# A change to a kernel

A Trainium2 kernel in raw Bass. Each change is traced through the code before it is run; then its result is given, and at the end why.

## The inputs

From the reference program:

~~~python
D_MODEL = 2048
BATCH = 1
SEQ = 256
DEPTH = 2
HEAD_DIM = 64
DIFF_HEADS = 8
DIFF_QK = 2 * DIFF_HEADS * HEAD_DIM
DIFF_V_DIM = 2 * HEAD_DIM
DIFF_V = DIFF_HEADS * DIFF_V_DIM
Q_BLOCK = 128
SWA_Q_HEADS = 16
SWA_KV_HEADS = 2
SWA_GROUP = SWA_Q_HEADS // SWA_KV_HEADS
SWA_WINDOW = 128
SWA_BLOCK = 128
SWA_Q = SWA_Q_HEADS * HEAD_DIM
SWA_KV = SWA_KV_HEADS * HEAD_DIM
EVEN_SPLITS = [DIFF_QK, DIFF_QK, DIFF_V, SWA_Q, SWA_KV, SWA_KV]
EVEN_IN = sum(EVEN_SPLITS)
MIX_WIDTH = DIFF_V + SWA_Q
LRU_WIDTH = D_MODEL
LRU_BLOCKS = 8
LRU_BLOCK_DIM = LRU_WIDTH // LRU_BLOCKS
CONV_WIDTH = 4
LRU_C = 8.0
D_FF = 4 * D_MODEL
N_EVEN = (DEPTH + 1) // 2
N_ODD = DEPTH // 2
EPS = 1e-6
DEPTH_2 = 1
ATTN_WIDTH = D_MODEL // 2
SSM_WIDTH = D_MODEL - ATTN_WIDTH
HEAD_DIM_2 = 128
N_HEADS = ATTN_WIDTH // HEAD_DIM_2
ROT_DIM = HEAD_DIM_2 // 4
ROPE_THETA = 500000.0
DILATED_PATTERNS = ((128, 1), (512, 4), (2048, 16))
ATT_BLOCK = 128
SSM_GROUP = 16
SSM_STATE = 64
DT_MIN = 1e-3
def setup_inputs(seed=0):
    out = dict(first_inputs(seed))
    for name, value in second_inputs(seed + 1).items():
        if name != "x":
            out[name + "_2"] = value
    return out
def setup_inputs(seed=0):
    import zlib
    import numpy as np
    out = dict(_drawn_inputs(seed))
    spreads = {}
    factors = {'even_sinks': 3.428,
     'odd_gate_b': 8.0,
     'norm1_g_2': 8.0,
     'a_re_2': 64.0,
     'a_im_2': 57.04,
     'log_dt_2': 64.0,
     'b_re_2': 64.0,
     'b_im_2': 64.0,
     'c_re_2': 64.0,
     'c_im_2': 64.0,
     'b_glu_2': 28.19,
     'norm2_g_2': 7.657,
     'final_g_2': 7.766}
    for name, (base, spread) in spreads.items():
        noise = np.random.default_rng([zlib.crc32(name.encode()), seed]).standard_normal(out[name].shape)
        drawn = base * np.exp(spread * noise) if base else spread * noise
        out[name] = __import__('jax').numpy.asarray(drawn.astype(out[name].dtype))
    for name, factor in factors.items():
        out[name] = (out[name] * factor).astype(out[name].dtype)
    return out
~~~

## The kernel

This version passes the check below. Parts that the changes do not touch are left out, as marked.

~~~python
from collections import namedtuple
from contextlib import ExitStack, contextmanager
import math
import numpy as np
import concourse.bass as bass
from concourse import mybir
F32 = mybir.dt.float32
F32R = mybir.dt.float32r
ALU = mybir.AluOpType
ACT = mybir.ActivationFunctionType
AX_X = mybir.AxisListType.X
P = 128
SEQ = 256
M = SEQ // P
D = 2048
KT = D // P
CH = 512
KU = 2
UNIT = KU * CH
NCH = D // CH
RAW_SLOTS, RING, AHEAD = 6, 5, 3
# ... lines 22 to 26 left out
HALF = SEQ // 2
# ... lines 28 to 37 left out
SEMAPHORES = {
# ... lines 39 to 60 left out
    "half_used": "tensor: the products of a chunk's first token tile are done",
    "half_free_act": "scalar has read a chunk's first token tile out of PSUM",
    "half_free_dve": "vector has read a chunk's first token tile out of PSUM",
    "psum_free_act": "scalar has read a chunk out of its PSUM pair",
    "psum_free_dve": "vector has read a chunk out of its PSUM pair",
# ... lines 66 to 69 left out
    "flip_read": "scalar: the right halves of a chunk that comes out turned are in stg",
    "summed": "vector: the two halves of a chunk that comes out turned are added up, its four banks are free",
    "squared": "scalar: sums of squares of a chunk, or of a token tile of it, are written, tmp is free",
    "tot_ready": "vector: the tokens' sums of squares are added up",
    "root_ready": "scalar: root of the mean square + eps",
    "rs_ready": "vector: its reciprocal, the stage's rms factors",
    "gain_loaded0": "an even chunk of a gain is on all partitions (16 a chunk)",
    "gain_loaded1": "the same for an odd chunk",
    "gain_used": "vector: it is multiplied in",
    "x_ready": "vector: a chunk of the residual stream (of a token tile, in a lead with a norm) is up to date",
    "out_ready_dve": "vector: a chunk of the last two of a token tile is normed",
    "out_ready_act": "scalar: a chunk of the first two",
# ... lines 82 to 88 left out
    "a_probs": "vector: the difference of a pair's probabilities, or 1 / sum with the sink",
    "a_scaled": "scalar: a window item's probabilities times 1 / sum",
    "a_turned": "tensor: the probabilities are turned in PSUM",
    "a_copied": "vector: and copied to SBUF",
    "a_mixed": "tensor: the product with v is in PSUM",
    "a_out": "scalar: and in SBUF",
# ... lines 95 to 99 left out
    "w_hi": "scalar: the hi part of two tiles of the window attention",
    "w_lo": "vector: the lo part",
    "conv_begun": "scalar: the convolution's first tap and its bias",
    "conv_done": "vector: the other taps",
# ... lines 104 to 114 left out
    "b_raw_loaded": "S5's B is in SBUF",
# ... lines 116 to 119 left out
    "c_loaded": "a group's C is in SBUF (64 a group)",
    "b_padded": "gpsimd: a group's B and a B at their places among zeros",
    "b_turned": "tensor: these and C are turned in PSUM",
    "b_copied": "scalar: the turned B and a B are in SBUF",
    "c_copied": "scalar: the turned C is in SBUF",
    "c_scaled": "gpsimd: and C a",
    "k0_ready": "tensor: C B of a group is in PSUM",
    "k0_copied": "scalar: and in SBUF",
    "rot_made": "gpsimd: a group's rotations exp(2 i theta k)",
    "b_stored": "a group's B is in the scratch in DRAM",
    "c_stored": "a group's C is",
# ... lines 131 to 140 stand in the diff
    "scanned": "vector: a group's scans",
    "rot_used": "vector: they are turned forth, the rotations are read",
    "h_ready": "vector: a group's states",
    "y_ready": "tensor: C h of a group is in PSUM",
    "y_read": "vector: y = C h + D u of a group is in u2",
# ... lines 146 to 149 left out
    "y_hi": "scalar: the hi part of two tiles of it",
    "y_lo": "vector: the lo part",
    "gate_ready": "scalar: the tanh of the glu's gate, of two tiles",
    "z_ready": "vector: four times the gate times gelu(y)",
    "z_hi": "scalar: the hi part of two tiles of that",
# ... lines 155 to 161 left out
    "d_copied": "vector: copied to SBUF",
    "d_mixed": "tensor: the product with v, features on the partitions",
# ... lines 164 to 173 left out
Pending = namedtuple("Pending", "kind ps to width")
class Tally:
    def __init__(self):
        self.n, self.turn, self.stride, self.evacuated_by = {}, None, {}, None
    def add(self, name, k=1):
        self.n[name] = self.n.get(name, 0) + k
        return self.at(name)
    def any(self, name, back=0):
        return self.n.get(name, 0) > back
    def at(self, name, back=0):
        value = self.n.get(name, 0) - back
        return value if self.turn is None or not self.stride.get(name) else self.turn * self.stride[name] + value
    @contextmanager
    def loop(self, turn, trips, **stride):
        before = dict(self.n)
# ... lines 189 to 195 left out
def build(nc, i, out):
    x_in = i["x"].rearrange("a (m p) d -> p (a m) d", p=P)
    out_v = out.rearrange("a (m p) d -> p (a m) d", p=P)
    def rows(ap):
        return ap.rearrange("(t p) n -> p t n", p=P)
    w_even_in, w_even_out = rows(i["even_w_in"][0]), rows(i["even_w_out"][0])
    w_odd_in, w_odd_out = rows(i["odd_w_in"][0]), rows(i["odd_w_out"][0])
    w_mlp1 = [rows(i["mlp_w1"][l]) for l in range(2)]
    w_mlp2 = [rows(i["mlp_w2"][l]) for l in range(2)]
    w_gates = i["odd_gate_w"][0].rearrange("g n (t p) e -> p g (n t) e", p=P)
    w_in2, w_glu, w_out2 = rows(i["w_in_2"][0]), rows(i["w_glu_2"][0]), rows(i["w_out_2"][0])
    w_gate2, w_up2, w_down2 = rows(i["w_gate_2"][0]), rows(i["w_up_2"][0]), rows(i["w_down_2"][0])
    with ExitStack() as ctx:
        base = 18688
        K = 1024
        def at(name, offset, shape, dt=F32):
            return nc.alloc_sbuf_tensor_at(name, [P] + shape, dt, offset=base + int(offset * K))
# ... lines 213 to 240 left out
        qk2, v2, u2 = at("qk2", 96, [16, SEQ]), at("v2", 112, [M, 1024]), at("u2", 120, [8, SEQ])
# ... lines 242 to 245 left out
        rot_o, rot_t = at("rot_o", 178, [2, 4, HALF]), at("rot_t", 182, [2, 2, HALF])
        b_pad, b_out = at("b_pad", 184, [4, 4, 32]), at("b_out", 200, [4, P])
        c_in, c_out = at("c_in", 202, [2, 2, 64]), at("c_out", 203, [5, P])
        log_dt = at("log_dt", 191.5, [2])
        rots = [at("rot0", 144, [2, 4, HALF]), at("rot1", 148, [2, 4, HALF])]
        s5_v = at("s5_v", 152, [4, 4 * HALF])
# ... lines 252 to 258 stand in the diff
        assert base + int(205.5 * K) <= 229344
        pair = [ctx.enter_context(nc.psum_tensor(f"pair{k}", [P, M, CH], F32)) for k in range(2)]
        turn_ps = ctx.enter_context(nc.psum_tensor("turn_ps", [P, 4, SEQ], F32))
        misc_ps = ctx.enter_context(nc.psum_tensor("misc_ps", [P, 2, CH], F32))
        scratch_b = nc.dram_tensor("scratch_b", (8, P, 4 * P), F32).ap()
        scratch_c = nc.dram_tensor("scratch_c", (8, P, 5 * P), F32).ap()
        scratch_r = nc.dram_tensor("scratch_r", (8, P, 8 * HALF), F32).ap()
        sems = {name: ctx.enter_context(nc.semaphore(name)) for name in SEMAPHORES}
        SS, SSX, TOT, ROOT, RPOST, RS, LAM = 0, 8, 16, 18, 20, 22, 24
# ... lines 268 to 272 left out
            return stat[:, a:a + n]
        decay2 = stat[:, 160:160 + SSM_TILES]
        BU, Y_LAST, GLU, OUT_SSM, OUT_ATT = 13, 61, 64, 72, 88
# ... lines 276 to 281 stand in the diff
        def item_step(slot, first):
            k, r = divmod(slot - first, 3)
            return k if r == 0 and 0 <= k < 8 else None
        def pairs(ap):
            return ap.rearrange("p k (two n) -> p k n two", two=2)
        def natural(ap):
            return ap.rearrange("p k (n two) -> p k n two", two=2)
# ... lines 289 to 302 left out
        ROOTED, NORMED = {76: (0, 0, 6), 84: (1, 6, 8)}, {77: (0, 0, 6), 85: (1, 6, 8)}
# ... lines 304 to 306 left out
        class Program:
            BANKS = ((turn_ps[:].rearrange("p (a two) s -> p a (two s)", two=2), pair[0][:]), (pair[1][:], misc_ps[:]))
            TURNED = ("copy", "relu2", "gelu", "rope", "up", "kv")
            BY = {"kv": "psum_free_act", "copy": "psum_free_act", "relu2": "psum_free_act", "gelu": "psum_free_act",
                  "rope": "psum_free_act", "tokens": "psum_free_act", "silu": "psum_free_act",
# ... lines 312 to 321 left out
            def nothing(self, *_, **__):
                pass
            setup = params = chunk = gates = s5_params = glu = final = mix_at = heads_at = prepare = nothing
            def turn_slot(self, prev, units, kind):
# ... lines 326 to 329 left out
                return 4 if prev.kind == "rope" or prev.kind == "gelu" == kind else min(3, units - 2)
            def lead_psum(self, k):
                if k % 3 == 0:
                    return [turn_ps[:, 2 * h].rearrange("p (k s) -> p k s", s=P) for h in range(2)]
                ps = (pair[1], misc_ps)[k % 3 - 1]
                return [ps[:, h, 0:SEQ].rearrange("p (k s) -> p k s", s=P) for h in range(2)]
            def late_psum(self, p, plain=False):
                if plain and p == 2:
                    return [turn_ps[:, 2 * h:2 * h + 2] for h in range(2)]
                ps = (pair[1], misc_ps, None, pair[1])[p] if plain else (pair[1], misc_ps)[p - 2]
                return [ps[:, h].rearrange("p (k s) -> p k s", s=SEQ) for h in range(2)]
            HALF = {"psum_free_act": "half_free_act", "psum_free_dve": "half_free_dve"}
            def half_chunk(self, kind):
                self.T.add("half_used")
                self.T.add(self.HALF[self.BY[kind]])
        class Sync(Program):
            def setup(self):
                k = 0
                for part in range(4):
                    cols = slice(part * CH, (part + 1) * CH)
                    self.eng.dma_start(xres[:, :, cols], x_in[:, :, cols]).then_inc(sems[f"x_loaded{part}"], 16)
                    for _ in range((1, 2, 2, 1)[part]):
# ... lines 352 to 391 left out
            def chunk(self, kind, w, units=8, width=CH, lead=None, slot=None, prep=None, order=None, **_):
# ... lines 393 to 395 left out
                cols = slice(col0, col0 + width) if isinstance(col0, int) else bass.ds(col0, width)
                for j in range(units):
# ... lines 398 to 400 left out
                    each = UNIT // width
                    k = each * (order[j] if order else j)
                    tiles = slice(t0 + k, t0 + k + each) if isinstance(t0, int) else bass.ds(t0 + k, each)
                    self.unit(src[:, tiles, cols], width)
# ... lines 405 to 408 left out
            def s5_params(self, step):
                if step == 0:
                    self.eng.wait_ge(sems["x_ready"], self.T.at("x_ready"))
                    for ri, name in enumerate(("b_re_2", "b_im_2")):
                        self.eng.dma_start(b_raw[:, ri], i[name][0].rearrange("(t g) n q -> (g n) t q", g=2)
                                           ).then_inc(sems["b_raw_loaded"], 16)
            def prepare(self, g, j):
# ... lines 416 to 419 left out
                if j == 7 and g < 8:
                    if g:
                        self.eng.wait_ge(sems["b_turned"], g)
                    for ri, name in enumerate(("c_re_2", "c_im_2")):
                        for twice in range(2):
                            self.eng.dma_start(c_in[:, ri, twice],
                                               i[name][0].rearrange("(t g) q n -> (g q) t n", g=8)[:, g]
                                               ).then_inc(sems["c_loaded"], 16)
            def store(self, g):
                self.eng.wait_ge(sems["b_copied"], g + 1)
                self.eng.dma_start(scratch_b[g], b_out[:].rearrange("p a b -> p (a b)")).then_inc(sems["b_stored"], 16)
# ... lines 431 to 435 left out
                self.eng.dma_start(scratch_r[g], rot_o[:].rearrange("p a b c -> p (a b c)")
                                   ).then_inc(sems["rot_stored"], 16)
            def load_b(self, g):
# ... lines 439 to 447 stand in the diff
                self.eng.dma_start(c_w[:].rearrange("p a b -> p (a b)"), scratch_c[g]).then_inc(sems["cw_loaded"], 16)
            def load_rotation(self, g):
                if g >= 2:
# ... lines 451 to 453 left out
            def mix_at(self, slot):
                if slot == 16:
# ... lines 456 to 458 left out
                    self.eng.wait_ge(sems["b_zeroed"], 1)
                    self.load_b(0)
                    self.load_rotation(0)
                    self.load_c(0)
                    self.load_rotation(1)
                    for k in range(2):
                        a = K_MASK + (2 + k) * SEQ
                        self.eng.dma_start(mask[:, k], i["consts"][:, a:a + SEQ]).then_inc(sems["masks_loaded"], 16)
                g = s5_step(slot, 12)
                if g is not None and g < 7:
                    self.load_b(g + 1)
                g = s5_step(slot, 16)
                if g is not None and g < 6:
                    self.load_rotation(g + 2)
                g = s5_step(slot, 18)
# ... lines 474 to 478 left out
            def glu(self, prev):
                for half in range(2):
                    for k in range(4):
                        t = KU * Y_ORDER[k]
                        self.unit(w_glu[:, t:t + KU, half * CH:half * CH + CH])
                        self.mix_at(GLU + 4 * half + k)
            def final(self):
                for m in range(M):
                    for who, n in (("out_ready_act", 0), ("out_ready_dve", 3), ("out_ready_act", 1), ("out_ready_dve", 2)):
                        self.eng.wait_ge(sems[who], self.T.add(who))
                        cols = slice(n * CH, (n + 1) * CH)
                        self.eng.dma_start(out_v[:, m, cols], acc[:, m, cols]).then_inc(sems["stored"], 16)
                self.eng.wait_ge(sems["stored"], 16 * 4 * M)
        class Scalar(Program):
            unsquared = None
            def setup(self):
# ... lines 495 to 500 left out
                nc.scalar.activation(col[:, 0:32], misc_ps[:, 0, 0:32], ACT.Copy).then_inc(sems["col_ready"], 1)
                self.eng.wait_ge(sems["col_ready"], self.T.add("col_ready"))
            def params(self, step):
                if step == 0:
# ... lines 505 to 508 left out
                ins.then_inc(sems["col_ready"], 1)
                self.eng.wait_ge(sems["col_ready"], self.T.add("col_ready"))
            def convs(self, n):
                for _ in range(n):
# ... lines 513 to 523 left out
            def evac(self, kind, ps, m, dst=None, width=CH):
# ... lines 525 to 529 left out
                if by == "psum_free_act":
# ... lines 531 to 539 left out
                    if kind == "kv":
                        for c, to in ((0, stg[:, m, 0:P]), (P, v_swa[:, m])):
                            nc.scalar.activation(to, ps[:, m, c:c + P], ACT.Copy, scale=st(RS + m))
                        for c in range(2):
                            a = nc.scalar.activation(stg[:, m, P + 64 * c:P + 64 * c + 64],
                                                     ps[:, m, 64 - 64 * c:128 - 64 * c], ACT.Copy, scale=st(RS + m))
                    else:
                        to = stg[:, m, 0:width] if dst is None else dst[:, m]
                        a = nc.scalar.activation(to, ps[:, m, 0:width], func, scale=scale)
                    a.then_inc(sems[by if m else self.HALF[by]], 1)
# ... lines 550 to 571 left out
            def split(self, to):
# ... lines 573 to 576 left out
                    self.eng.wait_ge(sems["split_done"], T.at("split_done"))
# ... lines 578 to 584 left out
                elif to[0] in ("plain", "halves"):
                    self.eng.wait_ge(sems["turned"], T.at("turned"))
                    if to[0] == "plain":
                        a = nc.scalar.activation(to[1], turn_ps[:], ACT.Copy)
                    else:
# ... lines 590 to 595 stand in the diff
                    T.add("split_hi")
                T.add("split_done")
            def split_conv(self, to):
# ... lines 599 to 603 left out
            def chunk(self, kind, w, units=8, width=CH, prev=None, lead=None, to=None, dst=None, n=0, ss=True,
                      more=False, final=False, gate=None, lru=None, constant=False, slot=None, slot1=None, prep=None, bank=0,
                      stage=None, tail=False, parts=(), xlead=None, order=None, **_):
                T, ps = self.T, pair[bank]
                T.add("pe", units)
                if lead and lead.kind != "plain":
# ... lines 610 to 613 left out
                    self.evac(kind, ps, 0, dst, width)
                    self.conv()
                else:
                    at = self.turn_slot(prev, units, kind)
                    for j in range(units - AHEAD + 1 if tail else units):
                        if j == units - 1 and kind != "flip":
# ... lines 620 to 622 left out
                            self.evac(kind, ps, 0, dst, width)
# ... lines 624 to 639 left out
                        if j == (0 if units == 4 else 1) and self.unsquared is not None:
# ... lines 641 to 644 left out
                        if j == (4 if units == 8 else 1) and stage is not None and n < NCH - 1:
# ... lines 646 to 684 left out
            def flip_read(self, prev):
                T, halves = self.T, stg[:].rearrange("p m (f s) -> p m f s", s=SEQ)
                self.eng.wait_ge(sems["unit_used"], self.flip_pe)
                self.eng.wait_ge(sems["split_done"], T.at("split_done"))
# ... lines 689 to 836 left out
            def gate(self, c, g):
                T, ps = self.T, (pair[1], misc_ps)[g]
# ... lines 839 to 866 left out
            def heads_at(self, slot):
# ... lines 868 to 874 left out
                if slot in ROOTED:
                    _, a, e = ROOTED[slot]
# ... lines 877 to 935 left out
            def prepare(self, g, j):
# ... lines 937 to 951 left out
                if j == 6 and g < 8:
                    self.eng.wait_ge(sems["k0_ready"], g + 1)
                    for k in range(4):
                        rows = slice(32 * k, 32 * k + 32)
                        a = nc.scalar.activation(c_out[rows, 4, rows], misc_ps[rows, 0, 0:32], ACT.Copy)
                    a.then_inc(sems["k0_copied"], 1)
            def mix_at(self, slot):
                g = s5_step(slot, -1)
                if g is not None:
                    self.eng.wait_ge(sems["b_zeroed"], 1)
                    if g:
                        self.eng.wait_ge(sems["scanned"], g)
                    nc.scalar.activation(decays[:, :, 1:HALF],
                                         decay2[:, 4 * g:4 * g + 4].unsqueeze(2).to_broadcast([P, 4, HALF - 1]), ACT.Copy
# ... lines 966 to 1004 left out
            def gelu_square(self, part):
                a, b = GELU_PARTS[part]
                self.eng.wait_ge(sems["y_read"], b)
                nc.scalar.activation(glu_tiles(a, b), u2[:, a:b], ACT.Square).then_inc(sems["y_square"], 1)
# ... lines 1009 to 1012 left out
            def y_hi(self, n):
                tiles = slice(2 * Y_ORDER[n], 2 * Y_ORDER[n] + 2)
                self.eng.wait_ge(sems["y_gelu"], (1, 1, 2, 3)[n])
                nc.scalar.activation(natural(yt_h[:, tiles]), pairs(u2[:, tiles]), ACT.Copy).then_inc(sems["y_hi"], 1)
            def glu(self, prev):
                T = self.T
                self.glu_base = T.n["pe"]
# ... lines 1020 to 1026 stand in the diff
            def glu_gate(self, half):
                self.eng.wait_ge(sems["unit_used"], self.glu_base + 4 * half + 4)
                flat = pair[1 - half][:].rearrange("p m (k s) -> p (m k) s", s=SEQ)
                for e in range(4):
# ... lines 1031 to 1071 left out
                        nc.scalar.activation(y, y, ACT.Copy, scale=st(RS + m)).then_inc(sems["out_ready_act"], 1)
        class Vector(Program):
            def setup(self):
# ... lines 1075 to 1081 stand in the diff
                    a = nc.vector.tensor_copy(prow[64:96, 2, 64 * g:64 * g + 64],
# ... lines 1083 to 1089 stand in the diff
            def conv(self):
                T, u = self.T, self.T.n.get("unit", 0)
                if T.turn is None and u == UNITS:
# ... lines 1093 to 1098 left out
            def evac(self, kind, ps, m, dst=None, width=CH, pe=None):
# ... lines 1100 to 1125 left out
                if kind == "up":
                    a = nc.vector.scalar_tensor_tensor(stg[:, m], ps[:, m], st(RS + m), stg[:, m], ALU.mult, ALU.mult)
                elif kind == "first":
                    a = nc.vector.tensor_scalar(dst[:, m], ps[:, m], st(RS2 + m), None, ALU.mult)
                elif kind == "sum":
                    a = nc.vector.scalar_tensor_tensor(dst[:, m], ps[:, m], st(RS2 + m), dst[:, m], ALU.mult, ALU.add)
                elif kind == "set":
                    a = nc.vector.tensor_copy(dst[:, m], ps[:, m])
                else:
                    a = nc.vector.tensor_tensor(dst[:, m], ps[:, m], dst[:, m], ALU.add)
                a.then_inc(sems[by if m else self.HALF[by]], 1)
# ... lines 1137 to 1177 left out
                a.then_inc(sems["split_done"], 1)
# ... lines 1179 to 1195 left out
                                        prev.to[0].bitcast(F32), ALU.subtract).then_inc(sems["split_done"], 1)
# ... lines 1197 to 1223 left out
                a.then_inc(sems["split_done"], 1)
            def chunk(self, kind, w, units=8, width=CH, prev=None, lead=None, to=None, dst=None, n=0, ss=True,
                      more=False, final=False, gate=None, lru=None, constant=False, slot=None, slot1=None, bank=0,
                      stage=None, tail=False, parts=(), xlead=None, order=None, **_):
                T, ps = self.T, pair[bank]
# ... lines 1229 to 1287 left out
            def first_lead(self, lead):
                self.conv()
                self.eng.wait_ge(sems["col_ready"], self.T.add("col_ready"))
# ... lines 1291 to 1300 left out
            def post_lead(self, lead):
                T = self.T
                self.eng.wait_ge(sems["col_ready"], T.at("col_ready"))
# ... lines 1304 to 1331 left out
                halves = st(SSX, 8).rearrange("p (m n) -> p m n", m=M)[:, :, 0:2]
                nc.vector.tensor_reduce(st(TOT, M), halves, AX_X, ALU.add).then_inc(sems["tot_ready"], 1)
# ... lines 1334 to 1351 left out
            def apply_gain(self, n):
                T, cols = self.T, slice(n * CH, (n + 1) * CH)
# ... lines 1354 to 1376 left out
                    a.then_inc(sems["split_done"], 1)
# ... lines 1378 to 1391 left out
            def residual(self, p, m):
                T, cols = self.T, slice(p * CH, (p + 1) * CH)
# ... lines 1394 to 1409 left out
                    a.then_inc(sems["split_done"], 1)
# ... lines 1411 to 1422 left out
                        a.then_inc(sems["split_done"], 1)
# ... lines 1424 to 1637 left out
            def turn_back(self, g):
                c, s = rots[g % 2][:, 0], rots[g % 2][:, 1]
                xr, xi = (pair[1][:, k].rearrange("p (j n) -> p j n", j=4) for k in range(2))
                self.eng.wait_ge(sems["bu_ready"], g + 1)
# ... lines 1642 to 1644 left out
                both = rots[g % 2][:].rearrange("p a j n -> p a (j n)")
# ... lines 1646 to 1659 left out
            def turn_forth(self, g):
                c, s = rots[g % 2][:, 0], rots[g % 2][:, 1]
                both = rots[g % 2][:].rearrange("p a j n -> p a (j n)")
# ... lines 1663 to 1762 left out
            def gained(self, n):
                T, cols = self.T, slice(n * CH, (n + 1) * CH)
# ... lines 1765 to 1789 left out
        class Tensor(Program):
# ... lines 1791 to 1822 left out
            def pair_free(self):
                T, last = self.T, self.last_by
                for name in ("psum_free_act", "psum_free_dve"):
                    if name == last:
                        self.eng.wait_ge(sems[self.HALF[name]], T.at(self.HALF[name]))
# ... lines 1828 to 1835 left out
                self.eng.wait_ge(sems["split_done"], self.T.at("split_done"))
# ... lines 1837 to 1844 left out
            def chunk(self, kind, w, x=None, units=8, width=CH, prev=None, lead=None, to=None, n=0, x_tiles=None,
                      slot=None, slot1=None, prep=None, bank=0, ready=None, tail=False, final=False, parts=(), order=None, **_):
                T, ps = self.T, pair[bank]
# ... lines 1848 to 1864 left out
                groups = [range(head)] + [range(j, j + 1) for j in range(head, units - end)]
                if head < units:
                    groups.append(range(units - end, units))
                for group in groups:
                    whole = len(group) == 1
                    for m in range(1 if whole else M):
                        if m and 0 in group:
                            self.other_half_free()
                        for j in group:
                            if j == at and m == 0:
                                self.turn(prev)
                            if j == units - end and m == 0 and prev and kind in ("add", "set", "into", "sum", "first"):
                                self.eng.wait_ge(sems["split_done"], T.at("split_done"))
# ... lines 1878 to 1885 left out
                            if tail and not final and (m, j) == (1, units - 1):
                                self.turn_tile(0)
                            self.part_wait(ready, j, m)
                            self.unit(x, ps, self.tile(x_tiles, width, order[j] if order else j), j == 0, j == units - 1, width,
# ... lines 1890 to 1899 left out
                        if not whole and m == 0:
                            T.n["unit"] -= len(group)
                    if not whole:
                        for j in group:
# ... lines 1904 to 1907 left out
                    if lead and lead.kind == "first" and group[-1] in (1, 3):
                        self.turn_part(2 + group[-1] // 2)
                    for p, what, at_j in parts:
                        if what == "turn" and group[-1] == at_j:
# ... lines 1912 to 1919 left out
                return Pending(kind, ps, to, width) if kind in self.TURNED else None
            def flip_chunk(self, x, prev, to, n, units):
# ... lines 1922 to 1928 left out
                self.eng.wait_ge(sems["split_done"], self.settled)
                at = self.turn_slot(prev, units, "flip")
                for j in range(units):
                    if j == at:
                        self.turn(prev)
                        self.settled = T.at("split_done")
                    r = T.n["unit"] % RING
# ... lines 1936 to 1947 stand in the diff
                T.add("summed")
                T.add("staged")
                return Pending("flip", None, to, n)
            def own_half_free(self, m):
                last = self.last_by
                name = last if m else self.HALF[last]
# ... lines 1954 to 1956 left out
                self.eng.wait_ge(sems["split_done"], self.T.n["lead_base"] + before + j % 2 + 1)
# ... lines 1958 to 1963 left out
                    self.eng.wait_ge(sems["split_done"], T.n["lead_base"] + 2)
# ... lines 1965 to 1976 left out
                self.eng.wait_ge(sems["split_done"], T.n["lead_base"] + 2 * p)
# ... lines 1978 to 1991 left out
                self.eng.wait_ge(sems["split_done"], T.n["lead_base"] + (2 * k - 4 if k >= 3 else 0))
# ... lines 1993 to 2005 left out
                    self.eng.wait_ge(sems["split_done"], self.T.n["lead_base"] + 1 + j)
# ... lines 2007 to 2024 left out
                    self.eng.wait_ge(sems["split_done"], T.n["lead_base"] + 2 * (n - 1))
# ... lines 2026 to 2033 left out
            def gates(self, c):
                T = self.T
                self.eng.wait_ge(sems["split_done"], T.at("split_done"))
                if c:
                    self.eng.wait_ge(sems["gate_free"], 2 * c)
                for g in range(2):
                    ps, r = (pair[1], misc_ps)[g], T.n["unit"] % RING
# ... lines 2041 to 2069 left out
                    self.eng.wait_ge(sems["split_done"], self.T.at("split_done"))
# ... lines 2071 to 2120 left out
                    self.eng.wait_ge(sems["split_done"], self.T.at("split_done"))
# ... lines 2122 to 2126 left out
            def prepare(self, g, j):
                if g is None or g >= 8:
                    return
                if j == 2:
# ... lines 2131 to 2134 left out
                    for kind in range(4):
                        nc.tensor.transpose(pair[1][:, 0, kind * P:(kind + 1) * P],
                                            b_pad[:, kind].rearrange("p a b -> p (a b)"), ident[:])
                    for ri in range(2):
                        a = nc.tensor.transpose(pair[1][:, 1, ri * P:(ri + 1) * P],
                                                c_in[:, ri].rearrange("p a b -> p (a b)"), ident[:])
                    a.then_inc(sems["b_turned"], 1)
                if j == 5:
# ... lines 2143 to 2145 left out
                    for ri in range(2):
                        for k in range(4):
                            rows = slice(32 * k, 32 * k + 32)
                            a = nc.tensor.matmul(misc_ps[rows, 0, 0:32], b_pad[:, ri, k], c_out[:, ri, rows],
# ... lines 2150 to 2158 stand in the diff
                k = item_step(slot, GLU + 4)
                if k is not None:
                    self.item_mix(k)
                k = item_step(slot, GLU + 2)
                if k is not None:
                    self.item_turn(k)
                k = item_step(slot, GLU - 2)
# ... lines 2166 to 2181 stand in the diff
                to = misc_ps[:, g % 2]
                self.eng.wait_ge(sems["h_ready"], g + 1)
                self.eng.wait_ge(sems["cw_loaded"], 16 * (g + 1))
                if g >= 2:
                    self.eng.wait_ge(sems["y_read"], g - 1)
                nc.tensor.matmul(to[:, 0:HALF], c_w[:, 4], u2[:, g, 0:HALF], start=True, stop=False,
                                 skip_group_check=True)
                for ri, h in enumerate(states):
                    for j in range(4):
                        rows = slice(32 * j, 32 * j + 32)
                        nc.tensor.matmul(to[rows, 1:HALF], c_w[:, 2 + ri, rows], h[:, j, 0:HALF - 1], start=False,
                                         stop=ri == 1, skip_group_check=True)
                for ri, h in enumerate(states):
                    for j in range(4):
                        rows = slice(32 * j, 32 * j + 32)
                        a = nc.tensor.matmul(to[rows, HALF:SEQ], c_w[:, ri, rows], h[:, j], start=ri == 0,
                                             stop=ri == 1, skip_group_check=True)
                a.then_inc(sems["y_ready"], 1)
            def item_scores(self, k):
                pr, m = ITEMS[k]
                keys, tok = (m + 1) * P, slice(m * P, (m + 1) * P)
                if k in (0, 4):
                    self.eng.wait_ge(sems["split_done"], self.T.at("split_done"))
# ... lines 2205 to 2216 left out
                    self.eng.wait_ge(sems["split_done"], self.T.at("split_done"))
# ... lines 2218 to 2223 left out
            def item_mix(self, k):
# ... lines 2225 to 2228 left out
                for s in range(2):
                    head = slice((2 * pr + s) * P, (2 * pr + s + 1) * P)
# ... lines 2231 to 2234 left out
            def glu(self, prev):
                T = self.T
                for half in range(2):
                    flat = pair[1 - half][:].rearrange("p m (k s) -> p (m k) s", s=SEQ)
# ... lines 2239 to 2242 left out
                    for kk in range(4):
# ... lines 2244 to 2247 left out
                        h, l = (w[:, r].rearrange("p (t n) -> p t n", t=KU) for w in (hi, lo))
                        for e in range(4):
                            cols = slice(e * P, (e + 1) * P)
# ... lines 2251 to 2266 left out
        class Pool(Program):
# ... lines 2268 to 2282 left out
            def s5_params(self, step):
# ... lines 2284 to 2286 left out
                self.eng.wait_ge(sems["col_ready"], 1)
# ... lines 2288 to 2359 left out
            def gates(self, c):
                T, tiles = self.T, slice(4 * c, 4 * c + 4)
# ... lines 2362 to 2367 left out
            def chunk(self, kind, w, lead=None, slot=None, prep=None, units=8, **_):
# ... lines 2369 to 2375 left out
                if slot is not None:
                    for j in range(units):
                        self.mix_at(slot + j)
            def prepare(self, g):
                T, tiles = self.T, slice(4 * g, 4 * g + 4)
# ... lines 2381 to 2421 left out
            def mix_at(self, slot):
                if slot == 8:
                    self.eng.wait_ge(sems["c_scaled"], 8)
                    self.eng.wait_ge(sems["k0_ready"], 8)
                    self.eng.wait_ge(sems["rot_stored"], 16 * 8)
# ... lines 2427 to 2432 stand in the diff
        def x_cols(n):
            return xres[:, :, n * CH:(n + 1) * CH]
        def ht_part(j):
# ... lines 2436 to 2462 left out
        def swiglu_group(e, g, hidden, lead=None, last=False):
# ... lines 2464 to 2470 left out
            for n in range(NCH):
                e.chunk("into", (w_down2, g * KT, n * CH), x=HT, dst=x_cols(n), n=n, units=2 * hidden, ss=False,
                        prev=prev if n == 0 else None, final=last, tail=last and n == NCH - 1)
        def model(e):
            e.setup()
            prev = None
            for c, at in ((6, 0), (8, 8), (7, 12), (0, 20), (2, 28), (4, 36), (1, 44), (3, 52), (5, 60)):
                w = (w_even_in, 0, c * CH)
                if c in (4, 5):
                    prev = e.chunk("tokens", w, x=XT, prev=prev, dst=v0[:, :, (c - 4) * CH:(c - 3) * CH], more=True,
                                   order=(4, 5, 6, 7, 0, 1, 2, 3) if c == 5 else None,
                                   slot1=at)
                elif c == 8:
                    prev = e.chunk("kv", w, x=XT, prev=prev, units=4, width=SEQ, to=(None, k_swa[:], 2), slot1=at)
# ... lines 2485 to 2490 left out
            for n in range(NCH):
                e.chunk("set", (w_even_out, 8, n * CH), x=XT, x_tiles=(8, 10, 12, 14), units=4, dst=acc_cols(n), ss=False,
                        slot1=OUT_WIN + 4 * n, ready="window" if n == 0 else None)
            for n in range(NCH):
                e.chunk("add", (w_even_out, 0, n * CH), x=XT, x_tiles=(0, 2, 4, 6), units=4, dst=acc_cols(n), n=n,
# ... lines 2496 to 2515 left out
            for k, c in enumerate((6, 7, 4, 5, 2, 3, 0, 1)):
                w, lead = (w_in2, 0, c * CH), Lead("post", C_NORM1, 4, *XT) if k == 0 else None
                more = dict(x=XT, prev=prev, lead=lead, slot=8 * k, prep=8 + k if k < 2 else None)
                if c in (4, 5):
                    prev = e.chunk("tokens", w, dst=v2[:, :, (c - 4) * CH:(c - 3) * CH], more=True, **more)
                elif c < 4:
                    prev = e.chunk("rope", w, to=("plain", qk2[:, 4 * c:4 * c + 4]), **more)
                else:
                    prev = e.chunk("copy", w, to=("halves", u2[:, 4 * (c - 6):4 * (c - 6) + 4]), **more)
            e.glu(prev)
            for n in range(NCH):
                e.chunk("into", (w_out2, 8, n * CH), x=XT, x_tiles=(0, 2, 4, 6), units=4, dst=x_cols(n),
                        slot=OUT_SSM + 4 * n, bank=int(n == 0), ready="z" if n == 0 else None)
            for n in range(NCH):
                e.chunk("into", (w_out2, 0, n * CH), x=XT, x_tiles=(8, 10, 12, 14), units=4, dst=x_cols(n),
                        slot=OUT_ATT + 4 * n, ready="mix" if n == 0 else None, parts=SPLIT[n], xlead=norm2)
            swiglu_group(e, 0, 4, lead=norm2)
            swiglu_group(e, 1, 4)
            swiglu_group(e, 2, 3, last=True)
            e.final()
        block = ctx.enter_context(nc.Block())
        @block.sync
        def _(sp):
            model(Sync(sp))
        @block.scalar
        def _(act):
            model(Scalar(act))
        @block.vector
        def _(dve):
            model(Vector(dve))
        @block.tensor
        def _(pe):
            model(Tensor(pe))
        @block.gpsimd
        def _(pool):
            model(Pool(pool))
def shape_constants():
    f32 = np.float32
    q, k = np.arange(P)[:, None], np.arange(SEQ)[None, :]
    dist = q + P - k
    causal = dist >= 0
    count = ((dist <= 128).astype(int) + (dist % 4 == 0) + (dist % 16 == 0)) * causal
# ... lines 2558 to 2583 left out
~~~

## The check

Each version is built for the chip and then run in the instruction-level simulator with its race detector on. The run must end, and the outputs must be finite and agree with the reference within bounds. A version can fail by a data race, a semaphore race, a deadlock, NaN or inf, wrong values, a read of memory that it has not written, or a refusal by the build. The simulator fills memory that was never written with NaN and refuses most reads of bytes that still belong to an earlier tile. The race detector takes semaphore waits and drains, with what follows from them, as order. Queue order serves between TensorE's matmuls and transposes, except in the row-tile case below; on another engine it does not order a compute instruction's write after an earlier compute instruction's read, whatever the distance. It also counts as data races, when nothing orders them, two engines on one PSUM bank and 32-partition quadrant, reads included; two matmuls from different row tiles of one tiling mode into one bank and quadrant; and two Pool instructions in which different Q7 cores both read or both write the same 16 partitions, the cores being counted from each operand's start partition. A wait on an engine's compute instruction covers its earlier compute instructions. Most reads of SBUF or PSUM bytes last written under another tensor's name are refused, padding included.

## Change 1, to the kernel above

~~~diff
--- before.py
+++ after.py
@@ -131,10 +131,11 @@
     "rot_stored": "a group's rotations are",
     "b_zeroed": "gpsimd: b_w and decays are zero",
     "decayed": "scalar: a group's decays are in decays, zero at each state's first place",
-    "b_loaded": "a group's B is back in SBUF (64 a group)",
+    "b_loaded": "a group's B is back in SBUF (128 a group)",
     "cw_loaded": "a group's C is (16 a group)",
     "rot_loaded0": "an even group's rotations are (16 a group)",
     "rot_loaded1": "an odd group's rotations are (16 a group)",
+    "u_paired": "gpsimd: two groups' u, both tokens of a pair beside each other on the partitions",
     "bu_ready": "tensor: B u of a group is in PSUM",
     "bu_used": "vector: it is read and turned back",
     "bu_summed": "vector: and its two parts are added up",
@@ -252,7 +253,8 @@
         h_re, t_1, t_2, g_re = (s5_v[:, j].rearrange("p (j n) -> p j n", j=4) for j in range(4))
         g_im, h_im = at("g_im", 187.5, [4, HALF])[:], at("h_im", 189.5, [4, HALF])[:]
         decays = at("decays", 200, [4, HALF])
-        b_w, c_w = at("b_w", 177, [4, 4, P]), at("c_w", 185, [5, P])
+        b_w, c_w = at("b_w", 177, [4, 2, P]), at("c_w", 185, [5, P])
+        u_pair = at("u_pair", 181, [4, 2, HALF])
         states = [h_re, h_im]
         glu_z = [at("glu_z0", 192, [4, SEQ]), at("glu_z1", 196, [4, SEQ])]
         yt_h, yt_l = at("yt_h", 144, [8, SEQ], F32R), at("yt_l", 152, [8, SEQ], F32R)
@@ -276,6 +278,7 @@
         ITEMS = [(pr, m) for pr in range(4) for m in range(M)]
         GELU_PARTS = ((0, 4), (4, 6), (6, 8))
         Y_ORDER = (1, 0, 2, 3)
+        u_split = []
         def s5_step(slot, after):
             g, r = divmod(slot - BU - after, 6)
             return g if r == 0 and 0 <= g < 8 else None
@@ -439,9 +442,10 @@
                 if g:
                     self.eng.wait_ge(sems["bu_ready"], g)
                 for j in range(4):
-                    rows = slice(32 * j, 32 * j + 32)
-                    self.eng.dma_start(b_w[rows, j].rearrange("p a b -> p (a b)"), scratch_b[g, rows]
-                                       ).then_inc(sems["b_loaded"], 16)
+                    for token in range(2):
+                        row, kinds = 64 * token + 32 * (j % 2), slice((2 - 2 * token) * P, (4 - 2 * token) * P)
+                        self.eng.dma_start(b_w[row:row + 32, j].rearrange("p a b -> p (a b)"),
+                                           scratch_b[g, 32 * j:32 * j + 32, kinds]).then_inc(sems["b_loaded"], 16)
             def load_c(self, g):
                 if g:
                     self.eng.wait_ge(sems["y_ready"], g)
@@ -590,6 +594,8 @@
                         a = nc.scalar.activation(to[1].rearrange("p k (two n) -> p k two n", two=2),
                                                  turn_ps[:].rearrange("p k (n two) -> p k two n", two=2), ACT.Copy)
                     a.then_inc(sems["split_done"], 1)
+                    if to[0] == "halves":
+                        u_split.append(T.at("split_done", -1))
                 elif to[0] is not None:
                     self.eng.wait_ge(sems["turned"], T.at("turned"))
                     nc.scalar.activation(to[0], turn_ps[:], ACT.Copy).then_inc(sems["split_hi"], 1)
@@ -1020,7 +1026,7 @@
                 T.add("pe", 8)
                 for j in range(8):
                     self.conv()
-                    if j == 2:
+                    if j == 1:
                         self.split(prev.to)
                     self.mix_at(GLU + j)
                 T.add("psum_free_act", 2)
@@ -1075,7 +1081,8 @@
                 nc.vector.memset(guard, GUARD)
                 nc.vector.memset(eps_col, EPS).then_inc(sems["eps_ready"], 1)
             def params(self, step):
-                if step == 0:
+                if step:
+                    self.T.add("col_ready")
                     return
                 self.eng.wait_ge(sems["rows_loaded"], 16 * N_ROWS)
                 for g in range(2):
@@ -1083,7 +1090,6 @@
                                               log_dt[64:96, g:g + 1].to_broadcast([32, 64]))
                 a.then_inc(sems["rows_ready"], 1)
                 self.T.add("rows_ready")
-                self.T.add("col_ready")
             def convs(self, n):
                 for _ in range(n):
                     self.conv()
@@ -1936,12 +1942,16 @@
                     self.eng.wait_ge(sems["lo_ready"], T.at("unit", -1))
                     h, l = (w[:, r].rearrange("p (t n) -> p t n", t=KU) for w in (hi, lo))
                     for k in range(KU):
-                        t, s, e = KU * j + k, j == 0 and k == 0, j == units - 1 and k == KU - 1
+                        t, s = KU * j + k, j == 0 and k == 0
                         for f in range(4):
                             if s and f >= 2 and n % 2 == 0:
                                 self.own_half_free(f - 2)
                             ps, cols = self.BANKS[n % 2][f // 2][:, f % 2], slice(f * P, (f + 1) * P)
                             nc.tensor.matmul(ps, h[:, k, cols], xt_hl[:, t].rearrange("p two s -> p (two s)"), start=s, stop=False)
+                    for k in range(KU):
+                        t, e = KU * j + k, j == units - 1 and k == KU - 1
+                        for f in range(4):
+                            ps, cols = self.BANKS[n % 2][f // 2][:, f % 2], slice(f * P, (f + 1) * P)
                             a = nc.tensor.matmul(ps[:, 0:SEQ], l[:, k, cols], x[0][:, t], start=False, stop=e)
                     a.then_inc(sems["unit_used"], 1)
                     T.add("unit")
@@ -2150,9 +2160,11 @@
                                                  start=ri == 0, stop=ri == 1, skip_group_check=True)
                     a.then_inc(sems["k0_ready"], 1)
             def mix_at(self, slot):
-                g = s5_step(slot, 6)
-                if g is not None:
+                g = s5_step(slot, 7)
+                if g is not None and g < 7:
                     self.read_out(g)
+                if slot == Y_LAST:
+                    self.read_out(7)
                 g = s5_step(slot, 0)
                 if g is not None:
                     self.drive(g)
@@ -2166,16 +2178,14 @@
                 if k is not None:
                     self.item_scores(k)
             def drive(self, g):
-                if g in (0, 4):
-                    self.eng.wait_ge(sems["split_done"], self.T.at("split_done"))
-                self.eng.wait_ge(sems["b_loaded"], 64 * (g + 1))
+                self.eng.wait_ge(sems["u_paired"], g // 2 + 1)
+                self.eng.wait_ge(sems["b_loaded"], 128 * (g + 1))
                 if g:
                     self.eng.wait_ge(sems["bu_used"], g)
                 for ri in range(2):
                     for j in range(4):
                         to = pair[1][:, ri, j * HALF:(j + 1) * HALF]
-                        nc.tensor.matmul(to, b_w[:, j, 2 + ri], u2[:, g, 0:HALF], start=True, stop=False)
-                        a = nc.tensor.matmul(to, b_w[:, j, ri], u2[:, g, HALF:SEQ], start=False, stop=True)
+                        a = nc.tensor.matmul(to, b_w[:, j, ri], u_pair[:, g % 4, j // 2], start=True, stop=True)
                 a.then_inc(sems["bu_ready"], 1)
             def read_out(self, g):
                 h_re, h_im = states
@@ -2427,6 +2437,19 @@
                     self.eng.wait_ge(sems["b_stored"], 16 * 8)
                     nc.gpsimd.memset(decays[:], 0.0)
                     nc.gpsimd.memset(b_w[:], 0.0).then_inc(sems["b_zeroed"], 1)
+                if slot in (12, 32):
+                    self.pair_up(slot // 32)
+            def pair_up(self, c):
+                self.eng.wait_ge(sems["split_done"], u_split[c])
+                if c:
+                    self.eng.wait_ge(sems["bu_ready"], 4)
+                for g in (0, 2):
+                    for token in range(2):
+                        for h in range(2):
+                            a = nc.gpsimd.tensor_copy(
+                                u_pair[64 * token:64 * token + 64, g:g + 2, h],
+                                u2[64 * h:64 * h + 64, 4 * c + g:4 * c + g + 2, token * HALF:token * HALF + HALF])
+                    a.then_inc(sems["u_paired"], 1)
         XT, HT = (xt_h, xt_l), (ht_h, ht_l)
         def acc_cols(n):
             return acc[:, :, n * CH:(n + 1) * CH]
~~~

### Trace

1. The hunks, in order.
- The comment of `b_loaded` goes to 128 a group, and a new semaphore `u_paired` is added.
- `b_w` shrinks to `[4, 2, P]` at 177 KiB. A new tensor `u_pair` `[4, 2, HALF]` sits at 181 KiB.
- A build-time list `u_split` is added.
- `load_b` issues 8 DMAs a group in place of 4, each on 32 partitions.
- Scalar `split` records the `split_done` value of each "halves" split.
- Scalar `glu` moves `self.split(prev.to)` from `j == 2` to `j == 1`.
- Vector `params` (two hunks): the body runs at step 0, and the `col_ready` tally is added at the later steps.
- `flip_chunk` moves the `l` matmuls into a second loop.
- Tensor `mix_at` shifts `read_out` one slot later, with group 7 at `Y_LAST`.
- `drive` uses one matmul a slice, reading `u_pair` after `u_paired`.
- Pool gains `pair_up`, eight `tensor_copy` a call from `u2` into `u_pair`.

2. Space. `b_w` is 4·2·128·4 = 4096 B, from 177 to 181 KiB. `u_pair` is 4096 B, from 181 to 185 KiB. `c_w` starts at 185. The two together fill the old 8 KiB of `b_w`, so the total is unchanged.

3. Earlier owners of 181 to 185 KiB. `rot_o` spans 178 to 182, `rot_t` 182 to 184, and `b_pad` starts at 184. At slot 8 Pool waits on `c_scaled`, `k0_ready`, `rot_stored` and `b_stored`, and these precede the copies at slot 12 on the same sequencer. The copies write all 128 partitions and all of `u_pair`: two tokens × 64 rows, `g:g + 2` for g = 0 and 2, h = 0 and 1. No byte is read under an older name.

4. `load_b` and `drive`: is the contraction the same?
- Old form: rows 32j..32j+31 of `b_w[:, j]` are non-zero. Kinds 2+ri multiply `u2[:, g, 0:HALF]` and kinds ri multiply `u2[:, g, HALF:SEQ]`.
- New form, token 0: `kinds` is 2P..4P at row 32·(j%2). Token 1: `kinds` is 0..2P at row 64 + 32·(j%2).
- `u_pair[64*token + r, g % 4, h]` equals `u2[64*h + r, g, token half]`.
- For j = 3: h = 1 and row 32, so `u2` partitions 96..127 = 32j onward. For j = 0: h = 0 and row 0, partitions 0..31. Both match.
- The other rows stay zero from `memset(b_w[:], 0.0)`.
- 8 DMAs × 16 = 128 a group agrees with `128 * (g + 1)`. The loads of g+1 wait on `bu_ready` ≥ g+1, which follows that wait, so the threshold is met only by the full count.
- Each matmul opens and closes its own group on disjoint columns.

5. `u_split`. Scalar is traced before Pool, so the list is filled in time. `T.at("split_done", -1)` is the tally plus 1, taken before `T.add("split_done")`, which is this split's increment. The "halves" chunks are c = 6 and 7, at k = 0 and 1, so `u_split[0]` covers `u2[:, 0:4]` and `u_split[1]` covers `u2[:, 4:8]`.

6. Overwrite of `u_pair` at slot 32, and deadlock.
- `pair_up(1)` waits on `bu_ready` ≥ 4, which is `drive(3)` at slot 13 + 18 = 31. All readers of the first fill are then done.
- `drive(g)` waits on `u_paired` ≥ g//2 + 1: 1, 1, 2, 2, 3, 3, 4, 4. There are two increments a call and four in all.
- `drive(0)` is at slot 13 and `drive(4)` at slot 37, after the splits they depend on. No cycle shows.
- Vector's write of `u2[:, g]` follows `y_ready`, hence `h_ready`, `drive(g)` and `u_paired`, so Pool's reads come first.

7. The Pool copies among themselves. The check counts as a race two Pool instructions in which different Q7 cores both read or both write the same 16 partitions, with cores counted from each operand's start partition. The order for g = 0:

| Copy | token, h | Writes `u_pair` | Reads `u2` |
|---|---|---|---|
| a | 0, 0 | partitions 0..63 | partitions 0..63 |
| b | 0, 1 | 0..63 | 64..127 |
| c | 1, 0 | 64..127 | 0..63 |
| d | 1, 1 | 64..127 | 64..127 |

Counted from each operand's start, reads of 0..15 fall to core 0 in a and c, and reads of 64..79 fall to core 0 in b and d. Writes behave alike. Among the eight copies every 16-partition block is read by one core and written by one core, and the bytes written are disjoint.

8. The copies against their Pool neighbours. The instructions in front of them, at slot 8, are `nc.gpsimd.memset(decays[:], 0.0)` and `nc.gpsimd.memset(b_w[:], 0.0).then_inc(sems["b_zeroed"], 1)`.
- Both start at partition 0 and span 128, so partitions 64..79 are written by core 4.
- Copy c writes `u_pair[64:128]`, which starts at partition 64, so partitions 64..79 are written by core 0. Different cores write the same 16 partitions, and the rule as stated makes no exception for different bytes.
- The Trainium skill, GPSIMD Engine Reference, states that consecutive Pool instructions are no barrier between the cores.
- Does any wait put the memsets before `pair_up(0)`? Its only wait is `split_done` ≥ `u_split[0]`. Pool never waits on `b_zeroed` in the printed lines.
- Through other engines: Scalar waits on `b_zeroed` at `s5_step(slot, -1)`, slot 12. Sync waits on it at slot 16.
- The split behind `u_split[0]` belongs to chunk k = 0 and is done in chunk k = 1 near `turn_slot`, which is min(3, 6) = 3, slot 11. It must also precede `drive(0)` at slot 13.
- The exact place of `split` against `mix_at` in Scalar `chunk` is left out. The printed numbers put the turn at slot 11, before Scalar's wait at slot 12.
- On the printed lines, no wait orders the memsets before copies c and d. The pair is a data race by the check's rule on every schedule.

9. Vector `params`. The `col_ready` tally is now added on steps above 0, and the body runs at step 0. How often `params` is called, and where `rows_loaded` is raised and `rows_ready` awaited, is left out. With steps 0 and 1 the total stays at one add.

10. `flip_chunk`. The `h` matmul with `start=s` opens each bank first, and the `l` matmuls add later onto set bits. The sum is unchanged. `unit_used` stays on the last matmul.

11. `read_out(g)` now runs at slot 20 + 6g, up to 56 for g = 6, and at 61 for g = 7. At slot 61 `s5_step(61, 0)` gives g = 8, hence None. The waits on `h_ready`, `cw_loaded` and `y_read` move with it. `load_c(g + 1)` waits on `y_ready` ≥ g+1 near slot 31 + 6g by the printed `s5_step(slot, 18)`, with its argument left out, and that is after these slots.

12. Scalar `glu`: `split` at `j == 1` keeps its own wait on `turned`. The slot of Tensor's turn in `glu` is left out, so no cycle can be shown.

13. Weighing. Arithmetic, counts and names close in steps 2 to 6. The open fault is step 8: at slot 12, copy c writes partitions 64..127 as cores 0 to 3, unordered against the slot-8 memsets that wrote them as cores 4 to 7. It would close only if the awaited split followed Scalar's `b_zeroed` wait, and the printed slot numbers do not show that. Steps 9 and 12 rest on omitted lines and rank below it. The forecast is a data race on Pool.

Verdict before the run: it fails with a data race (chance of passing: 36 in 100).

### Result

The version failed with a data race.

~~~text
RaceCondition: Serialization hazard (Pool instruction with Q7 core 4 writing SBUF partitions 64-79 then Pool instruction with Q7 core 0 writing SBUF partitions 64-79): the earlier instruction is Pool instruction #330 and engine Pool is only synchronized with Pool instructions through #328 when the current instruction issues; two Q7 cores both reading, or both writing, the same 16 SBUF partitions at the same time can corrupt data and hang the Pool engine (seen on trn2 hardware). Make the Pool engine wait for the earlier instruction's completion before it issues the current one.
Earlier instruction:
I-29292 :  PL Memset out=[dt.float32@b_w_108_set:[[1024, 128], [1, 1024]]] mode=Const constant=0  update:S[b_zeroed]++1
Current instruction:
I-29296 :  PL TensorCopy out=[dt.float32@u_pair_110_set+65536:[[1024, 64], [256, 2], [1, 128]]] in=[dt.float32@u2_88_set+128:[[2048, 64], [256, 2], [1, 128]]] 
~~~

## Trying a fix

Step 8 found it. Instruction #330 is the `b_w` memset, core 4 on partitions 64-79; the current copy into `u_pair` writes them with core 0, while Pool is synchronized only through #328. `pair_up` needs Pool to wait for `b_zeroed`, which covers both memsets.

~~~diff
--- before.py
+++ after.py
@@ -2441,4 +2441,5 @@
                     self.pair_up(slot // 32)
             def pair_up(self, c):
+                self.eng.wait_ge(sems["b_zeroed"], 1)
                 self.eng.wait_ge(sems["split_done"], u_split[c])
                 if c:
~~~

`b_zeroed` rises once, on the last memset at slot 8, so the wait at slot 12 orders both memsets before all eight copies and cannot deadlock. No count or space changes. The copies agree in cores among themselves by step 7. What remains are faults that the first one hid: later Pool instructions and the earlier `split` in `glu`, both resting on left-out lines. They weigh little against a pass. Chance of passing: 86 in 100.

The patched version passed the check.

The run confirms that with Pool's wait on `b_zeroed` the check passes, the changes of steps 9 to 12 included, though none of these was tested alone; it was not run on a chip. The wait cures the fault. It gives up the overlap of the copies with the two memsets, and for `pair_up(1)` it is already met. It could also stand in `mix_at`, right after the memsets. Steps 9 and 12, as the forecast says, rest on left-out lines.

## Why change 1 failed

The check's rule decides: two Pool instructions in which different Q7 cores both read or both write the same 16 partitions race unless a wait or a drain orders them, even on different tensors. The Trainium skill, GPSIMD Engine Reference, states that consecutive Pool instructions are no barrier between cores. Before the change, no copy starting at partition 64 followed the slot-8 memsets in the printed lines.

The trace in hindsight. Step 8 decided it, down to the missing `b_zeroed` wait on Pool.

It rested on left-out lines for the place of Scalar's `split` against its `b_zeroed` wait. The message settles that: the awaited split does not cover the memset of `b_w`. The failing run stopped at copy c, so it tested step 7's clearing of the copies among themselves only in part; the patched version ran both calls, sixteen copies in all, and passed.

Steps 9, 11 and 12 also rested on left-out lines. The patched version keeps those hunks and passed, so no fault shows in them under the check. The trace named no second fault.

To carry over. When a Pool compute instruction is added, compare the start partitions of its SBUF operands with those of the Pool instructions before and after it. Where two both write, or both read, the same 16 partitions from different starts, whatever the tensor, check that a wait or a drain orders the later one after the earlier one's completion. The wait may also be on a later Pool compute instruction, or reach Pool through another engine.
